# A change to a kernel

A Trainium2 kernel in Tile. Each change is traced through the code before it is run; then its result is given, and at the end why.

## The inputs

From the reference program:

~~~python
D_MODEL = 1024
BATCH = 1
SEQ = 256
DEPTH = 2
DIFF_QK_DIM = 64
DIFF_V_DIM = 2 * DIFF_QK_DIM
N_DIFF_HEADS = (D_MODEL // 2) // DIFF_V_DIM
DIFF_WIDTH = N_DIFF_HEADS * DIFF_V_DIM
SG_GROUP_DIM = 128
N_SG_GROUPS = (D_MODEL // 2) // SG_GROUP_DIM
SG_WIDTH = N_SG_GROUPS * SG_GROUP_DIM
MIX_WIDTH = DIFF_WIDTH + SG_WIDTH
CHUNK = 128
QK_COLS = N_DIFF_HEADS * 2 * DIFF_QK_DIM
IN_COLS = 2 * QK_COLS + DIFF_WIDTH + 2 * SG_WIDTH
ROPE_THETA = 10000.0
Q_BLOCK = 128
N_EXPERT_GROUPS = 4
EXPERTS_PER_GROUP = 8
N_EXPERTS = N_EXPERT_GROUPS * EXPERTS_PER_GROUP
TOP_K_IN_GROUP = 2
D_EXPERT = 512
DEEPNORM_ALPHA = (2.0 * DEPTH) ** 0.25
DEEPNORM_BETA = (8.0 * DEPTH) ** -0.25
LN_EPS = 1e-5
ADA_SCALE = 0.1
kernel_name = "hymba_diffattn_sgmlp_hmoe_deepnorm"
~~~

The reference program's inputs, by name, type and shape:

~~~text
x: float32 [1, 256, 1024]
c: float32 [1, 1024]
w_ada: float32 [2, 1024, 6144]
b_ada: float32 [2, 6144]
w_in: float32 [2, 1024, 2560]
lambda_q1: float32 [2, 64]
lambda_k1: float32 [2, 64]
lambda_q2: float32 [2, 64]
lambda_k2: float32 [2, 64]
subln_g: float32 [2, 128]
sg_ln_g: float32 [2, 4, 128]
sg_ln_b: float32 [2, 4, 128]
w_spatial: float32 [2, 4, 128, 128]
b_spatial: float32 [2, 4, 128]
w_out: float32 [2, 1024, 1024]
ln1_g: float32 [2, 1024]
ln1_b: float32 [2, 1024]
w_group: float32 [2, 1024, 4]
b_group: float32 [2, 4]
w_router: float32 [2, 4, 1024, 8]
b_router: float32 [2, 4, 8]
w_gate: float32 [2, 32, 1024, 512]
w_up: float32 [2, 32, 1024, 512]
w_down: float32 [2, 32, 512, 1024]
ln2_g: float32 [2, 1024]
ln2_b: float32 [2, 1024]
~~~

## The kernel

This version passes the check below. Parts that the changes do not touch are left out, as marked.

~~~python
import math
from contextlib import ExitStack
import concourse.bass as bass
import concourse.tile as tile
from concourse import mybir
from concourse._compat import with_exitstack
F32 = mybir.dt.float32
BF16 = mybir.dt.bfloat16
I32 = mybir.dt.int32
AF = mybir.ActivationFunctionType
ALU = mybir.AluOpType
AX = mybir.AxisListType
PSUM = bass.MemoryType.PSUM
P = 128
SLOTS = 64
RING = 16
EPS = 1e-5
LNEXP = "natural_log_exp_and_others"
OFF = 1024.0
@with_exitstack
def kernel_body(
    ctx: ExitStack,
    tc: tile.TileContext,
    x, c, w_ada, b_ada, w_in, lambda_q1, lambda_k1, lambda_q2, lambda_k2, subln_g,
    sg_ln_g, sg_ln_b, w_spatial, b_spatial, w_out, ln1_g, ln1_b, w_group, b_group,
    w_router, b_router, w_gate, w_up, w_down, ln2_g, ln2_b, rope_cos, rope_sin,
    out,
):
    nc = tc.nc
    V, S, G, T = nc.vector, nc.scalar, nc.gpsimd, nc.tensor
    L = w_in.shape[0]
    D = x.shape[2]
    NT = x.shape[1]
    NTC = NT // P
    KD = D // P
    DE = w_gate.shape[3]
    KF = DE // P
    NE = w_gate.shape[1]
    NG = w_group.shape[2]
    EG = NE // NG
    NQ = NE // 4
    H = 4
    ALPHA = (2.0 * L) ** 0.25
    HALF = D // 2
    ctx.enter_context(tc.manual_schedule())
    ring = ctx.enter_context(tc.tile_pool(name="ring", bufs=RING))
    const = ctx.enter_context(tc.tile_pool(name="const", bufs=1))
    small = ctx.enter_context(tc.tile_pool(name="small", bufs=2))
    rows = ctx.enter_context(tc.tile_pool(name="rows", bufs=2))
    pa = ctx.enter_context(tc.tile_pool(name="pa", bufs=2, space=PSUM))
    py = ctx.enter_context(tc.tile_pool(name="py", bufs=2, space=PSUM))
    pm = ctx.enter_context(tc.tile_pool(name="pm", bufs=2, space=PSUM))
    stream = []
    def add(key, src):
        stream.append((key, src))
    def add_k(keys_srcs):
        for hf in range(2):
            for key, w in keys_srcs:
                add(key + (hf,), w.rearrange("(p k) f -> p k f", k=KD)[:, 4 * hf:4 * hf + 4, :])
    def add_ada(l, qs):
        add_k([(("ada", l, q), w_ada[l][:, q * 512:(q + 1) * 512]) for q in qs])
    def add_in(l, secs):
        for s in secs:
            add_k([(("in", l, s), w_in[l][:, s * 512:(s + 1) * 512])])
    def add_out(l):
        for hf in (1, 0):
            for h in range(2):
                add(("out", l, h, hf), w_out[l][hf * 512:(hf + 1) * 512, h * 512:(h + 1) * 512]
                    .rearrange("(k p) f -> p k f", p=P))
    def add_experts(l):
        for e in range(0, NE, 2):
            for nm, w in (("gate", w_gate), ("up", w_up)):
                add_k([((nm, l, e + j), w[l, e + j]) for j in (0, 1)])
            for h in range(2):
                for j in (0, 1):
                    add(("down", l, e + j, h), w_down[l, e + j][:, h * 512:(h + 1) * 512]
                        .rearrange("(k p) f -> p k f", p=P))
    Q_, K_, V_, U_, VS_ = 0, 1, 2, 3, 4
# ... lines 79 to 93 left out
    held = {}
    done_keys = set()
    pos = {"issued": 0, "done": 0}
    def pump(limit=RING):
        while pos["issued"] < len(stream) and pos["issued"] - pos["done"] < limit:
            key, src = stream[pos["issued"]]
            t = ring.tile([P, 4 * 512], F32, tag="w", name="w_" + "_".join(map(str, key)))
            v = t.rearrange("p (k f) -> p k f", k=4)
            nc.sync.dma_start(v, src)
            held[key] = v
            pos["issued"] += 1
    def done(*keys):
        done_keys.update(keys)
        while pos["done"] < len(stream) and stream[pos["done"]][0] in done_keys:
            held.pop(stream[pos["done"]][0])
            pos["done"] += 1
        pump()
    cT = const.tile([P, KD], F32, name="cT")
    nc.sync.dma_start(cT, c.rearrange("o (p k) -> (o p) k", k=KD))
    X = const.tile([P, NTC, KD, P], F32, name="X")
    hT = const.tile([P, KD, NT], F32, name="hT")
    def Xn(tci, half=None):
        v = X[:, tci] if half is None else X[:, tci, :, half * 64:(half + 1) * 64]
        return v.rearrange("t k p -> t p k")
    badac = const.tile([P, L, 6, KD], F32, name="badac")
    nc.sync.dma_start(badac, b_ada.rearrange("l (s p k) -> p l s k", s=6, k=KD))
    cos = const.tile([P, NTC, 32], F32, name="cos")
    nc.sync.dma_start(cos, rope_cos.rearrange("(c p) f -> p c f", p=P))
    sin = const.tile([P, NTC, 32], F32, name="sin")
# ... lines 123 to 127 left out
    ident = const.tile([P, P], F32, name="ident")
    G.memset(ident, 0.0)
    G.affine_select(ident, ident, pattern=[[-1, P]], base=0, channel_multiplier=1,
                    compare_op=ALU.not_equal, fill=1.0)
    identb = const.tile([P, P], BF16, name="identb")
    V.tensor_copy(identb, ident)
    maskb = const.tile([P, P], BF16, name="maskb")
    G.memset(maskb, 0.0)
    G.affine_select(maskb, maskb, pattern=[[-1, P]], base=0, channel_multiplier=1,
                    compare_op=ALU.is_ge, fill=-3.0e37)
    onesb = const.tile([P, P], BF16, name="onesb")
    G.memset(onesb, 1.0)
    upper = const.tile([P, P], BF16, name="upper")
    G.memset(upper, 1.0)
    G.affine_select(upper, upper, pattern=[[1, P]], base=0, channel_multiplier=-1,
                    compare_op=ALU.is_gt, fill=0.0)
    ones = const.tile([1, P], F32, name="ones")
    G.memset(ones, 1.0)
    iota = const.tile([P, SLOTS], F32, name="iota")
    G.iota(iota, pattern=[[1, SLOTS]], base=-int(OFF), channel_multiplier=0,
           allow_small_or_imprecise_dtypes=True)
    desc = const.tile([P, 8], F32, name="desc")
    G.iota(desc, pattern=[[-1, 8]], base=8, channel_multiplier=0, allow_small_or_imprecise_dtypes=True)
    epsc = const.tile([P, 1], F32, name="epsc")
    G.memset(epsc, EPS)
    dma = G.dma_start
    lncol = const.tile([P, 4, L, KD], F32, name="lncol")
    assert L == 2
    R_LN1G, R_LN1B, R_LN2G, R_LN2B, R_ADA, R_SG, R_BS, NROW = 0, 2, 4, 6, 8, 12, 14, 15
    rw = const.tile([NROW, D], F32, name="rw")
    rws = const.tile([NROW, 1], F32, name="rws")
    G.memset(rws, ALPHA)
    for r in (R_LN2G + L - 1, R_LN2B + L - 1):
        G.affine_select(rws, rws, pattern=[[0, 1]], base=-r, channel_multiplier=1,
                        compare_op=ALU.not_equal, fill=1.0)
    G.affine_select(rws, rws, pattern=[[0, 1]], base=R_ADA - 1, channel_multiplier=-1,
                    compare_op=ALU.is_ge, fill=1.0)
    sublnc = const.tile([P, L], F32, name="sublnc")
    brt = const.tile([NG + NE, L], F32, name="brt")
    selg = const.tile([P, 2], F32, name="selg")
    for i in range(2):
        V.tensor_tensor(selg[:, i:i + 1], ident[:, 64 * i:64 * i + 1], ident[:, 64 * i + 32:64 * i + 33], op=ALU.add)
    wrs = [const.tile([P, KD, NG + NE], F32, name=f"wr{l}") for l in range(L)]
    wTs = [const.tile([P, 4, P], F32, name=f"wT{l}") for l in range(L)]
    lam = const.tile([P, L], F32, name="lam")
    stage = {}
    def lam_init(l):
        return 0.8 - 0.6 * math.exp(-0.3 * l)
    def setup_loads(fp):
        dma(rw[R_LN1G:R_LN1G + L], ln1_g)
        dma(rw[R_LN1B:R_LN1B + L], ln1_b)
        dma(rw[R_LN2G:R_LN2G + L], ln2_g)
        dma(rw[R_LN2B:R_LN2B + L], ln2_b)
        for l in range(L):
            dma(rw[R_ADA + 2 * l:R_ADA + 2 * l + 2], b_ada[l].rearrange("(s d) -> s d", s=6)[2::3])
        dma(rw[R_SG:R_SG + L, 0:512], sg_ln_g.rearrange("l g f -> l (g f)"))
        dma(rw[R_SG:R_SG + L, 512:1024], sg_ln_b.rearrange("l g f -> l (g f)"))
        dma(rw[R_BS:R_BS + 1], b_spatial.rearrange("(o l) g t -> o (l g t)", o=1))
        dma(sublnc, subln_g.rearrange("l (p o) -> p l o", o=1))
        dma(brt[0:NG], b_group.rearrange("l (g o) -> g l o", o=1))
        dma(brt[NG:NG + NE], b_router.rearrange("l g (e o) -> (g e) l o", o=1))
        for i, w in enumerate((ln1_g, ln1_b, ln2_g, ln2_b)):
            dma(lncol[:, i], w.rearrange("l (p k) -> p l k", k=KD))
        lst = fp.tile([1, 2, 512], F32, tag="zv", name="lamst")
        lamv = lst[:, 0, :].rearrange("o (l v f) -> o l v f", l=L, v=4)
        for i, w in enumerate((lambda_q1, lambda_k1, lambda_q2, lambda_k2)):
            dma(lamv[:, :, i, :], w.rearrange("(o l) f -> o l f", o=1))
        stage["lam"] = lst
        for l in range(L):
            wsp = fp.tile([P, 4, P], F32, tag="e", name=f"wsp{l}")
            dma(wsp, w_spatial[l].rearrange("g t s -> t g s"))
            G.affine_select(wsp, wsp, pattern=[[0, 4], [-1, P]], base=0, channel_multiplier=1,
                            compare_op=ALU.is_ge, fill=0.0)
            stage["w", l] = wsp
        for l in range(L):
            st = fp.tile([P, 3 * P], F32, tag="aT", name=f"rst{l}")
            rg = st[:, 0:KD * NG].rearrange("p (k g) -> p k g", g=NG)
            dma(rg, w_group[l].rearrange("(p k) g -> p k g", k=KD))
            G.tensor_copy(wrs[l][:, :, 0:NG], rg)
            rr = st[:, P:P + KD * NE].rearrange("p (g k e) -> p g k e", g=NG, e=EG)
            dma(rr, w_router[l].rearrange("g (p k) e -> p g k e", k=KD))
            G.tensor_copy(wrs[l][:, :, NG:].rearrange("p k (g e) -> p g k e", g=NG), rr)
    def setup_compute():
        for l in range(L):
            wsp = stage.pop(("w", l))
            ps = pm.tile([P, 4, P], F32, tag="m", name=f"wTps{l}")
            for g in range(4):
                T.transpose(ps[:, g, :], wsp[:, g, :], ident)
            V.tensor_copy(wTs[l], ps)
        lst = stage.pop("lam")
        lamv = lst[:, 0, :].rearrange("o (l v f) -> o l v f", l=L, v=4)
        pr = lst[:, 1, 0:L * P].rearrange("o (l v f) -> o l v f", l=L, v=2)
        V.tensor_tensor(pr, lamv[:, :, 0::2, :], lamv[:, :, 1::2, :], op=ALU.mult)
        sm = const.tile([1, L, 2], F32, name="lamsm")
        V.tensor_reduce(sm, pr, axis=AX.X, op=ALU.add)
        ex = const.tile([1, L, 2], F32, name="lamex")
        S.activation(ex, sm, AF.Exp)
        lr = const.tile([1, L], F32, name="lamrow")
        V.tensor_tensor(lr, ex[:, :, 1], ex[:, :, 0], op=ALU.subtract)
        for l in range(L):
            V.tensor_scalar_add(lr[:, l:l + 1], lr[:, l:l + 1], -lam_init(l))
        ps = pm.tile([P, 512], F32, tag="m", name="lamps")
        T.matmul(ps[:, 0:L], ones, lr, start=True, stop=True)
        V.tensor_copy(lam, ps[:, 0:L])
    def spread(ps, r, c0, start, stop):
        T.matmul(ps, ident[0:NROW, r:r + 1].to_broadcast([NROW, P]), rw[:, c0:c0 + 512],
                 start=start, stop=stop)
    csl = const.tile([P, KD], F32, name="csl")
    S.activation(csl, cT, AF.Silu)
    csw = const.tile([P, KD, 32], F32, name="csw")
    V.tensor_copy(csw, csl.unsqueeze(2).to_broadcast([P, KD, 32]))
    S.preload_act_table_set(LNEXP)
    modc = const.tile([P, L, 4, KD], F32, name="modc")
    def ada_add(l, first, raw):
        src = 0 if first == 0 else 3
        V.tensor_tensor(modc[:, l, first:first + 2, :], raw, badac[:, l, src:src + 2, :], op=ALU.add)
    def ada_cols(l, first, base, pool):
        ps = pa.tile([P, 512], F32, tag="a", name=f"ada{l}_{base}")
        for k in range(KD):
            for j in range(4):
                T.matmul(ps[32 * j:32 * j + 32], csw[:, k, :], held["ada", l, base + j, k // 4][:, k % 4, :],
                         start=(k == 0), stop=(k == KD - 1))
            if k % 4 == 3:
                done(*[("ada", l, base + j, k // 4) for j in range(4)])
        r = pool.tile([P, 512], F32, tag="t2", name=f"adar{l}_{first}")
        S.copy(r, ps)
        raw = small.tile([P, 2, KD], F32, tag="adaraw", name=f"adaraw{l}_{first}")
        for k0 in (0, 4):
            tp = pm.tile([64, 4, 2, 2, 32], F32, tag="m", name="adaT")
# ... lines 257 to 262 left out
    def ada_cols_first(l, first, base, pool, x_in):
        raw = small.tile([P, 2, KD], F32, tag="adaraw", name=f"adaraw{l}_{first}")
        for q in range(4):
            ps = pa.tile([P, 512], F32, tag="a", name=f"ada{l}_{base}_{q}")
            for hf in range(2):
                w = held["ada", l, base + q, hf]
                for j in range(4):
                    T.matmul(ps[32 * j:32 * j + 32], csw[:, 4 * hf + j, :], w[:, j, :],
                             start=(hf == 0), stop=(hf == 1))
                done(("ada", l, base + q, hf))
            r = pool.tile([P, 512], F32, tag="t2", name=f"adar{l}_{first}_{q}")
            S.copy(r, ps)
            h = q % 2
            if q == 2:
                x_in()
            for k0 in (0, 4):
                tp = pm.tile([64, 4, 4, 32], F32, tag="m", name="adaT")
                for k in range(4):
                    T.transpose(tp[:, k].rearrange("p j c -> p (j c)"), r[:, k0 + k::KD], ident)
                V.tensor_reduce(raw[64 * h:64 * h + 64, q // 2, k0:k0 + 4], tp[:, :, :, 0], axis=AX.X, op=ALU.add)
        ada_add(l, first, raw)
    def gate_row(l, base, which, pool):
        ps = pa.tile([P, 512], F32, tag="a", name=f"gate{l}_{base}")
        row = ident[0:NROW, R_ADA + 2 * l + which // 3:R_ADA + 2 * l + which // 3 + 1].to_broadcast([NROW, 32])
        for i in range(2):
            T.matmul(ps[64 * i:64 * i + 32], row, rw[:, i * 512:(i + 1) * 512], start=True, stop=False)
        for k in range(0, KD, 2):
            for i in range(2):
                w = held["ada", l, base + i, k // 4]
                for j in range(2):
                    p0 = 64 * i + 32 * j
                    T.matmul(ps[p0:p0 + 32], csw[:, k + j, :], w[:, (k + j) % 4, :],
                             start=(k == 0 and j == 1), stop=(k == KD - 2))
            if k % 4 == 2:
                done(*[("ada", l, base + i, k // 4) for i in range(2)])
        r = pool.tile([P, 512], F32, tag="t2", name=f"gr{l}_{which}")
        S.copy(r, ps)
        full = rows.tile([P, D], F32, tag="row", name=f"gt{l}_{which}")
        for h in range(2):
            ps2 = pm.tile([P, 512], F32, tag="m", name="gtps")
            T.matmul(ps2, selg[:, h:h + 1].to_broadcast([P, P]), r, start=True, stop=True)
            V.tensor_scalar_add(full[:, h * 512:(h + 1) * 512], ps2, 1.0)
        return full
    def rescale_step(h, r, op):
        ps = pm.tile([P, 512], F32, tag="m", name="rsps")
        spread(ps, r, h * 512, True, True)
        for tci in range(NTC):
            V.tensor_tensor(Xn(tci, h), Xn(tci, h), ps.rearrange("t (p k) -> t p k", k=KD), op=op)
    def rescale(rg, rb):
        for h in range(2):
            rescale_step(h, rg, ALU.mult)
            rescale_step(h, rb, ALU.add)
    def affine_cols(l, sub):
        gc = small.tile([P, KD], F32, tag=f"gc{sub}", name=f"gc{l}_{sub}")
        bc = small.tile([P, KD], F32, tag=f"bc{sub}", name=f"bc{l}_{sub}")
        sh, sc = modc[:, l, 2 * sub, :], modc[:, l, 2 * sub + 1, :]
        V.tensor_scalar_add(gc, sc, 1.0)
        if sub == 0 and l == 0:
            V.tensor_copy(bc, sh)
            return gc, bc
        g, b = (lncol[:, 0, l], lncol[:, 1, l]) if sub else (lncol[:, 2, l - 1], lncol[:, 3, l - 1])
        V.tensor_tensor(bc, b, gc, op=ALU.mult)
        V.tensor_tensor(bc, bc, sh, op=ALU.add)
        V.tensor_tensor(gc, gc, g, op=ALU.mult)
        return gc, bc
    def rstd_of(dst, v, scale, shape, nm):
        ve = small.tile(shape, F32, tag="rs_v" + nm, name="rsv")
        V.tensor_scalar(ve, v, scale, EPS, op0=ALU.mult, op1=ALU.add)
        y = small.tile(shape, F32, tag="rs_y" + nm, name="rsy")
        S.activation(y, ve, AF.Ln)
        S.activation(y, y, AF.Exp, scale=-0.5)
        t = small.tile(shape, F32, tag="rs_t" + nm, name="rst")
        if shape[1] == 1:
            V.scalar_tensor_tensor(t, y, ve, y, op0=ALU.mult, op1=ALU.mult)
        else:
            V.tensor_tensor(t, y, y, op=ALU.mult)
            V.tensor_tensor(t, t, ve, op=ALU.mult)
        V.tensor_scalar(t, t, -0.5, 1.5, op0=ALU.mult, op1=ALU.add)
        V.tensor_tensor(dst, y, t, op=ALU.mult)
    def mean_rstd(st):
        mv = small.tile([P, 2], F32, tag="mv", name="mv")
        V.bn_aggr(mv, st)
        rs = small.tile([P, 1], F32, tag="rs", name="rs")
        rstd_of(rs, mv[:, 1:2], 1.0, [P, 1], "ln")
        return mv[:, 0:1], rs
    def normalise(tci):
        st = small.tile([P, 2, 6], F32, tag="bnst", name="bnst")
        flat = X[:, tci].rearrange("t k p -> t (k p)")
        for h in range(2):
            V.bn_stats(st[:, h, :], flat[:, h * 512:(h + 1) * 512])
        mu, rs = mean_rstd(st)
        V.tensor_scalar(flat, flat, mu, rs, op0=ALU.subtract, op1=ALU.mult)
    def normalise_psum(tci, ps):
        st = small.tile([P, 2, 6], F32, tag="bnst", name="bnst")
        for h in range(2):
            V.bn_stats(st[:, h, :], ps[:, h, :])
        mu, rs = mean_rstd(st)
        nm = small.tile([P, 1], F32, tag="nm", name="nm")
        V.scalar_tensor_tensor(nm, mu, -1.0, rs, op0=ALU.mult, op1=ALU.mult)
        S.activation(Xn(tci, 1), ps[:, 1, :].rearrange("t (p k) -> t p k", k=KD), AF.Identity, scale=rs, bias=nm)
        V.tensor_scalar(Xn(tci, 0), ps[:, 0, :].rearrange("t (p k) -> t p k", k=KD), mu, rs,
                        op0=ALU.subtract, op1=ALU.mult)
    def make_hT(gc, bc, tci):
        for kk in range(0, KD, 4):
            ps = pm.tile([P, 4, P], F32, tag="m", name="hTps")
            for k in range(4):
                T.transpose(ps[:, k, :], X[:, tci, kk + k, :], ident)
            for i in range(4):
                k = kk + i
                dst = hT[:, k, tci * P:(tci + 1) * P]
                if i % 2 == 0:
                    V.tensor_scalar(dst, ps[:, i, :], gc[:, k:k + 1], bc[:, k:k + 1], op0=ALU.mult, op1=ALU.add)
                else:
                    S.activation(dst, ps[:, i, :], AF.Identity, scale=gc[:, k:k + 1], bias=bc[:, k:k + 1])
    def section(l, s, tci):
        ps = pa.tile([P, 512], F32, tag="a", name=f"sec{l}_{s}_{tci}")
        for k in range(KD):
            T.matmul(ps, hT[:, k, tci * P:(tci + 1) * P], held["in", l, s, k // 4][:, k % 4, :],
                     start=(k == 0), stop=(k == KD - 1))
            if tci == NTC - 1 and k % 4 == 3:
                done(("in", l, s, k // 4))
        return ps
    def mixing(l, fp, y_prev):
        gc, bc = affine_cols(l, 0)
        if l > 0:
            gt1 = gate_row(l, 4, 2, fp)
        for tci in range(NTC):
            if l > 0:
                normalise_psum(tci, y_prev[tci])
            make_hT(gc, bc, tci)
            if tci == 0:
                q0 = section(l, Q_, 0)
        if l == 0:
            for tci in range(NTC):
                G.tensor_scalar_mul(X[:, tci], X[:, tci], ALPHA)
        qk = fp.tile([P, 2, H, NT], F32, tag="qk", name="qk")
        wT = wTs[l]
        rq = {}
        def rope(ps, which, tci):
            pv = ps.rearrange("t (m h f) -> t m h f", h=2, f=32)
            a = fp.tile([P, 8, 2, 32], F32, tag="t2", name="ropea")
            b = fp.tile([P, 8, 2, 32], F32, tag="t2", name="ropeb")
            cb = cos[:, tci, :].unsqueeze(1).to_broadcast([P, 16, 32])
            sb = sin[:, tci, :].unsqueeze(1).to_broadcast([P, 8, 32])
            V.tensor_tensor(a.rearrange("t m h f -> t (m h) f"), ps.rearrange("t (m f) -> t m f", f=32), cb,
                            op=ALU.mult)
            V.tensor_tensor(b[:, :, 0, :], pv[:, :, 1, :], sb, op=ALU.mult)
            V.tensor_tensor(b[:, :, 1, :], pv[:, :, 0, :], sb, op=ALU.mult)
            V.tensor_tensor(a[:, :, 0, :], a[:, :, 0, :], b[:, :, 0, :], op=ALU.subtract)
            V.tensor_tensor(a[:, :, 1, :], a[:, :, 1, :], b[:, :, 1, :], op=ALU.add)
            rq[which, tci] = a.rearrange("t m h f -> t (m h f)")
        def qk_T(which, tci):
            a = rq.pop((which, tci))
            ps = pm.tile([P, H, P], F32, tag="m", name="qkTps")
            for h in range(H):
                T.transpose(ps[:, h, :], a[:, h * P:(h + 1) * P], ident)
            S.copy(qk[:, which, :, tci * P:(tci + 1) * P], ps)
        zv = fp.tile([P, NTC, 512], F32, tag="zv", name="zv")
        def vs_part(tci):
            ps = section(l, VS_, tci)
            S.activation(zv[:, tci, :], ps, AF.Gelu)
        def vs_norm():
            mv = small.tile([P, NTC, 4, 2], F32, tag="sgmv", name="sgmv")
            for tci in range(NTC):
                for g in range(4):
                    st = small.tile([P, 6], F32, tag="sgst", name="sgst")
                    V.bn_stats(st, zv[:, tci, g * P:(g + 1) * P])
                    V.bn_aggr(mv[:, tci, g, :], st)
            rs = small.tile([P, NTC, 4], F32, tag="sgrs", name="sgrs")
            rstd_of(rs.rearrange("p c g -> p (c g)"), mv[:, :, :, 1].rearrange("p c g -> p (c g)"), 1.0,
                    [P, NTC * 4], "sg")
            for tci in range(NTC):
                for g in range(4):
                    z = zv[:, tci, g * P:(g + 1) * P]
                    V.tensor_scalar(z, z, mv[:, tci, g, 0:1], rs[:, tci, g:g + 1], op0=ALU.subtract, op1=ALU.mult)
            for c0, op in ((0, ALU.mult), (512, ALU.add)):
                ps = pm.tile([P, 512], F32, tag="m", name="sgps")
                spread(ps, R_SG + l, c0, True, True)
                for tci in range(NTC):
                    V.tensor_tensor(zv[:, tci, :], zv[:, tci, :], ps, op=op)
        kcols = [(0, P), (P, 3 * P)]
        es = {}
        def scores(h):
            s_ps = py.tile([P, 2, 512], F32, tag="s", name=f"s{h}")
            for qc in range(2):
                c0, c1 = kcols[qc]
                for m in range(2):
                    T.matmul(s_ps[:, m, c0:c1], qk[64 * m:64 * m + 64, 0, h, qc * P:(qc + 1) * P],
                             qk[64 * m:64 * m + 64, 1, h, 0:(qc + 1) * P], start=True, stop=True)
                for m in range(2):
                    T.matmul(s_ps[:, m, c1 - P:c1], identb, maskb, start=False, stop=True,
                             skip_group_check=True)
            mx = small.tile([P, 2, 2], F32, tag="mx", name="mx")
            e = fp.tile([P, 2, 3 * P], F32, tag="e", name=f"e{h}")
            sm = small.tile([P, 2, 2], F32, tag="smx", name="smx")
            for qc in range(2):
                c0, c1 = kcols[qc]
                V.tensor_reduce(mx[:, qc, :], s_ps[:, :, c0:c1], axis=AX.X, op=ALU.max)
            V.tensor_scalar_mul(mx, mx, -0.125)
            for qc in range(2):
                c0, c1 = kcols[qc]
                for m in range(2):
                    S.activation(e[:, m, c0:c1], s_ps[:, m, c0:c1], AF.Exp, scale=0.125,
                                 bias=mx[:, qc, m:m + 1], accum_out=sm[:, qc, m:m + 1])
            V.reciprocal(sm, sm)
            V.tensor_scalar_mul(sm[:, :, 1], sm[:, :, 1], lam[:, l:l + 1])
            for qc in range(2):
                c0, c1 = kcols[qc]
                V.tensor_scalar_mul(e[:, 0, c0:c1], e[:, 0, c0:c1], sm[:, qc, 0:1])
                V.scalar_tensor_tensor(e[:, 0, c0:c1], e[:, 1, c0:c1], sm[:, qc, 1:2], e[:, 0, c0:c1],
                                       op0=ALU.mult, op1=ALU.add)
            es[h] = e
        aTs = {}
        def a_T(h):
            e = es.pop(h)
            ps = pm.tile([P, 3, P], F32, tag="m", name="aTps")
            for i in range(3):
                T.transpose(ps[:, i, :], e[:, 0, i * P:(i + 1) * P], ident)
            t = fp.tile([P, 3, P], F32, tag="aT", name=f"aT{h}")
            V.tensor_copy(t, ps)
            aTs[h] = t
        def att(qc, vv):
            o_ps = pa.tile([P, 512], F32, tag="a", name=f"att{qc}")
            ov = o_ps.rearrange("t (h d) -> t h d", h=H)
            for h in range(H):
                vh = slice(h * P, (h + 1) * P)
                if qc == 0:
                    T.matmul(ov[:, h, :], aTs[h][:, 0, :], vv[:, 0, vh], start=True, stop=True)
                else:
                    T.matmul(ov[:, h, :], aTs[h][:, 1, :], vv[:, 0, vh], start=True, stop=False)
                    T.matmul(ov[:, h, :], aTs[h][:, 2, :], vv[:, 1, vh], start=False, stop=True)
            return ov
        def att_norm(ov, qc):
            ss = small.tile([P, H], F32, tag="attss", name="attss")
            at = fp.tile([P, H, P], F32, tag="t2", name=f"at{qc}")
            for h in range(H):
                S.activation(at[:, h, :], ov[:, h, :], AF.Square, accum_out=ss[:, h:h + 1])
            rs = small.tile([P, H], F32, tag="attrs", name="attrs")
            rstd_of(rs, ss, 1.0 / P, [P, H], "at")
            V.tensor_tensor(at, ov, rs.unsqueeze(2).to_broadcast([P, H, P]), op=ALU.mult)
            return at
        def att_T(qc, at):
            ps = pm.tile([P, H, P], F32, tag="m", name="attT")
            for h in range(H):
                T.transpose(ps[:, h, :], at[:, h, :], ident)
            V.tensor_scalar(cat[:, :, qc * P:(qc + 1) * P], ps, sublnc[:, l:l + 1], 1.0 - lam_init(l),
                            op0=ALU.mult, op1=ALU.mult)
        def spatial():
            ps = py.tile([P, 2, 512], F32, tag="s", name="mix")
            for n in range(NTC):
                spread(ps[:, n, :], R_BS, l * 512, True, True)
                for g in range(4):
                    T.matmul(ps[:, n, g * P:(g + 1) * P], zv[:, n, g * P:(g + 1) * P], wT[:, g, :],
                             start=False, stop=True, skip_group_check=True)
                zn = zu[:, :, n * P:(n + 1) * P]
                V.tensor_tensor(zn, zn, ps[:, n, :].rearrange("c (g t) -> c g t", g=4), op=ALU.mult)
        zu = fp.tile([P, 4, NT], F32, tag="zu", name="zu")
        def u_part(g):
            ps = pa.tile([P, 512], F32, tag="a", name=f"u{g}")
            for k in range(KD):
                T.matmul(ps[:, 0:NT], held["in", l, U_, k // 4][:, k % 4, g * P:(g + 1) * P], hT[:, k, :],
                         start=(k == 0), stop=(k == KD - 1))
                if g == 3 and k % 4 == 3:
                    done(("in", l, U_, k // 4))
            S.activation(zu[:, g, :], ps[:, 0:NT], AF.Gelu)
        q1 = section(l, Q_, 1)
        rope(q0, 0, 0)
        qk_T(0, 0)
        rope(q1, 0, 1)
        if l == 0:
            V.tensor_scalar_mul(rw, rw, rws)
            gt1 = gate_row(l, 4, 2, fp)
        k0 = section(l, K_, 0)
        qk_T(0, 1)
        rope(k0, 1, 0)
        if l == 0:
            setup_compute()
        k1 = section(l, K_, 1)
        qk_T(1, 0)
        rope(k1, 1, 1)
        vs_part(0)
        qk_T(1, 1)
        vs_part(1)
        S.preload_act_table_set(LNEXP)
        u_part(0)
        vs_norm()
        u_part(1)
        u_part(2)
        u_part(3)
        S.preload_act_table_set(LNEXP)
        spatial()
        scores(0)
        scores(1)
        vv = fp.tile([P, NTC, 512], F32, tag="zv", name="vv")
        S.copy(vv[:, 0, :], section(l, V_, 0))
        a_T(0)
        scores(2)
        if l > 0:
            rescale_step(0, R_LN2G + l - 1, ALU.mult)
            rescale_step(0, R_LN2B + l - 1, ALU.add)
        a_T(1)
        scores(3)
        S.copy(vv[:, 1, :], section(l, V_, 1))
        if l + 1 < L:
            ada_cols(l + 1, 0, 0, fp)
        a_T(2)
        if l > 0:
            rescale_step(1, R_LN2G + l - 1, ALU.mult)
            rescale_step(1, R_LN2B + l - 1, ALU.add)
        a_T(3)
        cat = fp.tile([P, H, NT], F32, tag="qk", name="cat")
        ovs = [att(qc, vv) for qc in range(2)]
        o_ps = [py.tile([P, 2, 512], F32, tag="s", name=f"wo{tci}") for tci in range(NTC)]
        def wo(tci, h, hf):
            w = held["out", l, h, hf]
            for kk in range(4):
                T.matmul(o_ps[tci][:, h, :], (cat, zu)[hf][:, kk, tci * P:(tci + 1) * P], w[:, kk, :],
                         start=(hf == 1 and kk == 0), stop=(hf == 0 and kk == 3))
            if tci == NTC - 1:
                done(("out", l, h, hf))
# ... lines 583 to 587 left out
        for tci in range(NTC):
            for h in range(2):
                wo(tci, h, 0)
                residual(tci, h, o_ps[tci][:, h, :], gt1, fp)
            normalise(tci)
    def residual(tci, h, ps, gt, pool):
        t = pool.tile([P, 512], F32, tag="t2", name="res")
        V.tensor_tensor(t, ps, gt[:, h * 512:(h + 1) * 512], op=ALU.mult)
        xv = Xn(tci, h)
        V.tensor_tensor(xv, xv, t.rearrange("t (p k) -> t p k", k=KD), op=ALU.add)
    def one_hot_max(lg, n, nm):
        shape = [P, NTC, n]
        m = small.tile([P, NTC, 1], F32, tag="ohm" + nm, name="ohm" + nm)
        V.tensor_reduce(m, lg, axis=AX.X, op=ALU.max)
        oh = small.tile(shape, F32, tag="oh" + nm, name="oh" + nm)
        V.tensor_tensor(oh, lg, m.to_broadcast(shape), op=ALU.is_equal)
        V.tensor_tensor(oh, oh, desc[:, 0:n].unsqueeze(1).to_broadcast(shape), op=ALU.mult)
        f = small.tile([P, NTC, 1], F32, tag="ohf" + nm, name="ohf" + nm)
        V.tensor_reduce(f, oh, axis=AX.X, op=ALU.max)
        V.tensor_tensor(oh, oh, f.to_broadcast(shape), op=ALU.is_equal)
        return m, oh
    def routing(l, wr, fp):
        ada_cols(l, 2, 6, fp)
        gc, bc = affine_cols(l, 1)
        for tci in range(NTC):
            make_hT(gc, bc, tci)
        NL = NG + NE
        ps = pa.tile([P, 512], F32, tag="a", name="rt")
        for k in range(KD):
            T.matmul(ps[0:NL, 0:NT], wr[:, k, :], hT[:, k, :], start=(k == 0), stop=(k == KD - 1))
        lgT = fp.tile([NL, NT], F32, tag="zu", name="lgT")
        V.tensor_scalar_add(lgT, ps[0:NL, 0:NT], brt[:, l:l + 1])
        ps2 = pa.tile([P, 512], F32, tag="a", name="rt2")
        for tci in range(NTC):
            T.transpose(ps2[:, tci * NL:(tci + 1) * NL], lgT[:, tci * P:(tci + 1) * P], ident[0:NL, 0:NL])
        lg = small.tile([P, NTC, NL], F32, tag="lg", name="lg", bufs=1)
        V.tensor_copy(lg.rearrange("p c n -> p (c n)"), ps2[:, 0:NTC * NL])
        gt2 = gate_row(l, 10, 5, fp)
        gl = lg[:, :, 0:NG]
        gm, goh = one_hot_max(gl, NG, "g")
        ge = small.tile([P, NTC, NG], F32, tag="ge", name="ge")
        V.tensor_tensor(ge, gl, gm.to_broadcast([P, NTC, NG]), op=ALU.subtract)
        S.activation(ge, ge, AF.Exp)
        gp = small.tile([P, NTC, 1], F32, tag="gp", name="gp")
        V.tensor_reduce(gp, ge, axis=AX.X, op=ALU.add)
        V.reciprocal(gp, gp)
        sh4 = [P, NTC, NG, EG]
        big = small.tile(sh4, F32, tag="big", name="big", bufs=1)
        for tci in range(NTC):
            V.tensor_tensor(big[:, tci], lg[:, tci, NG:].rearrange("p (g e) -> p g e", g=NG),
                            goh[:, tci, :].unsqueeze(2).to_broadcast([P, NG, EG]), op=ALU.mult)
        sel = small.tile([P, NTC, EG], F32, tag="sel", name="sel")
        V.tensor_reduce(sel, big.rearrange("p c g e -> p c e g"), axis=AX.X, op=ALU.add)
        m1, o1 = one_hot_max(sel, EG, "a")
        V.scalar_tensor_tensor(sel, o1, -3.0e38, sel, op0=ALU.mult, op1=ALU.add)
        m2, o2 = one_hot_max(sel, EG, "b")
        d = small.tile([P, NTC, 1], F32, tag="dd", name="dd")
        V.tensor_tensor(d, m2, m1, op=ALU.subtract)
        S.activation(d, d, AF.Exp)
        w1 = small.tile([P, NTC, 1], F32, tag="w1", name="w1")
        V.tensor_scalar_add(w1, d, 1.0)
        V.reciprocal(w1, w1)
        V.tensor_tensor(w1, w1, gp, op=ALU.mult)
        w2 = small.tile([P, NTC, 1], F32, tag="w2", name="w2")
        V.tensor_tensor(w2, w1, d, op=ALU.mult)
        both = small.tile([P, NTC, EG], F32, tag="both", name="both")
        V.tensor_tensor(both, o1, o2, op=ALU.add)
        V.tensor_tensor(o1, o1, w1.to_broadcast([P, NTC, EG]), op=ALU.mult)
        V.tensor_tensor(o2, o2, w2.to_broadcast([P, NTC, EG]), op=ALU.mult)
        V.tensor_tensor(o1, o1, o2, op=ALU.add)
        comb = small.tile(sh4, F32, tag="comb", name="comb")
        mk = small.tile(sh4, BF16, tag="mk", name="mk")
        for tci in range(NTC):
            gb_ = goh[:, tci, :].unsqueeze(2).to_broadcast([P, NG, EG])
            V.tensor_tensor(mk[:, tci], gb_, both[:, tci, :].unsqueeze(1).to_broadcast([P, NG, EG]), op=ALU.mult)
            V.tensor_tensor(comb[:, tci], gb_, o1[:, tci, :].unsqueeze(1).to_broadcast([P, NG, EG]), op=ALU.mult)
        mkf = mk.rearrange("p c g e -> p c (g e)")
        ps3 = pa.tile([P, 512], F32, tag="a", name="rt3")
        pos_ps = ps3[:, 0:NTC * NE].rearrange("p (c e) -> p c e", e=NE)
        T.matmul(pos_ps[:, 0, :], upper, mkf[:, 0, :], start=True, stop=True)
        T.matmul(pos_ps[:, 1, :], upper, mkf[:, 1, :], start=True, stop=False)
        T.matmul(pos_ps[:, 1, :], onesb, mkf[:, 0, :], start=False, stop=True)
        cnt_ps = ps3[:, 128:128 + NE]
        T.matmul(cnt_ps, onesb, mkf[:, 0, :], start=True, stop=False)
        T.matmul(cnt_ps, onesb, mkf[:, 1, :], start=False, stop=True)
        posm = small.tile([P, NTC, NE], F32, tag="posm", name="posm")
        V.scalar_tensor_tensor(posm, mkf, -OFF, pos_ps, op0=ALU.mult, op1=ALU.add)
        ovc = small.tile([P, NTC, NE], F32, tag="ovc", name="ovc")
        V.tensor_scalar(ovc, pos_ps, float(SLOTS), None, op0=ALU.is_ge)
        V.tensor_tensor(ovc, ovc, comb.rearrange("p c g e -> p c (g e)"), op=ALU.mult)
        cm = small.tile([P, 1], F32, tag="cm", name="cm")
        V.tensor_reduce(cm, cnt_ps, axis=AX.X, op=ALU.max)
        ci = small.tile([P, 1], I32, tag="ci", name="ci")
        V.tensor_copy(ci, cm)
        return gc, bc, comb.rearrange("p c g e -> p c (g e)"), posm, ovc, ci, gt2
    def experts(l, gc, bc, comb, posm, gt2, mp):
        Gs, Ws, XTs = {}, {}, {}
        def selection(q):
            g = mp.tile([P, NTC, 4 * SLOTS], F32, tag="G", name=f"G{q}")
            for tci in range(NTC):
                sh = [P, 4, SLOTS]
                V.tensor_tensor(g[:, tci, :].rearrange("p (e s) -> p e s", s=SLOTS), iota.unsqueeze(1).to_broadcast(sh),
                                posm[:, tci, 4 * q:4 * q + 4].unsqueeze(2).to_broadcast(sh), op=ALU.is_equal)
            Gs[q] = g
        def weights(q):
            w = mp.tile([P, NTC, 4 * SLOTS], F32, tag="W", name=f"W{q}")
            for tci in range(NTC):
                sh = [P, 4, SLOTS]
                V.tensor_tensor(w[:, tci, :].rearrange("p (e s) -> p e s", s=SLOTS),
                                Gs[q][:, tci, :].rearrange("p (e s) -> p e s", s=SLOTS),
                                comb[:, tci, 4 * q:4 * q + 4].unsqueeze(2).to_broadcast(sh), op=ALU.mult)
            Ws[q] = w
        def gather(q):
            g = Gs[q]
            for j in range(2):
                XTs[2 * q + j] = mp.tile([P, KD, P], F32, tag="XT", name=f"XT{2 * q + j}", bufs=3)
            for kk in range(0, KD, 2):
                ps = pm.tile([P, 2, 2, P], F32, tag="m", name="gps")
# ... lines 706 to 709 left out
                for k in (kk, kk + 1):
                    for j in range(2):
                        dst = XTs[2 * q + j][:, k, :]
                        if j == 0:
                            V.tensor_scalar(dst, ps[:, k - kk, j, :], gc[:, k:k + 1], bc[:, k:k + 1],
                                            op0=ALU.mult, op1=ALU.add)
                        else:
                            S.activation(dst, ps[:, k - kk, j, :], AF.Identity,
                                         scale=gc[:, k:k + 1], bias=bc[:, k:k + 1])
        y = [py.tile([P, 2, 512], F32, tag="s", name=f"y{tci}") for tci in range(NTC)]
        wts, eos = {}, {}
        def proj(i, nm):
            xt = XTs[i]
            ps = pa.tile([P, 512], F32, tag="a", name=f"{nm}{i}")
            for k in range(KD):
                for j in range(2):
                    T.matmul(ps[64 * j:64 * j + 64], xt[:, k, 64 * j:64 * j + 64],
                             held[nm, l, 2 * i + j, k // 4][:, k % 4, :], start=(k == 0), stop=(k == KD - 1))
                if k % 4 == 3:
                    done(*[(nm, l, 2 * i + j, k // 4) for j in range(2)])
            return ps
        def scatter(i):
            wt, eo = wts.pop(i), eos.pop(i)
            for tci in range(NTC):
                for h in range(2):
                    T.matmul(y[tci][:, h, :], wt[:, tci, :], eo[:, h, :],
                             start=(i == 0), stop=(i == NE // 2 - 1))
        def add_x():
            for tci in range(NTC):
                for h in range(2):
                    T.matmul(y[tci][:, h, :], ident, Xn(tci, h), start=False, stop=False)
        def w_T(i):
            w = Ws[i // 2]
            ps = pm.tile([P, NTC, P], F32, tag="m", name="wtps")
            for tci in range(NTC):
                T.transpose(ps[:, tci, :], w[:, tci, (i % 2) * P:(i % 2 + 1) * P], ident)
            t = mp.tile([P, NTC, P], F32, tag="wt", name=f"wt{i}", bufs=1)
            S.copy(t, ps)
            wts[i] = t
# ... lines 749 to 751 left out
        for i in range(NE // 2):
            gps = proj(i, "gate")
            sg = mp.tile([P, 512], F32, tag="sg", name=f"sg{i}", bufs=1)
            S.activation(sg, gps, AF.Silu)
            ups = proj(i, "up")
            XTs.pop(i)
            a = mp.tile([P, 512], F32, tag="a", name=f"act{i}", bufs=1)
            V.tensor_tensor(a, sg, ups, op=ALU.mult)
# ... lines 760 to 768 left out
            ps = pm.tile([P, KF, P], F32, tag="m", name="atps")
            for kk in range(KF):
                T.transpose(ps[:, kk, :], a[:, kk * P:(kk + 1) * P], ident)
            aT = mp.tile([P, KF, P], F32, tag="aT", name=f"eaT{i}", bufs=1)
            V.tensor_copy(aT, ps)
            eo = mp.tile([P, 2, 512], F32, tag="eo", name=f"eo{i}", bufs=1)
            for h in range(2):
                ps = pm.tile([P, 512], F32, tag="m", name="dps")
                for kk in range(KF):
                    for j in range(2):
                        T.matmul(ps[64 * j:64 * j + 64], aT[:, kk, 64 * j:64 * j + 64],
                                 held["down", l, 2 * i + j, h][:, kk, :],
                                 start=(kk == 0), stop=(kk == KF - 1))
                V.tensor_tensor(eo[:, h, :], ps, gt2[:, h * 512:(h + 1) * 512], op=ALU.mult)
                done(*[("down", l, 2 * i + j, h) for j in range(2)])
            eos[i] = eo
            if i == NE // 2 - 3:
                rescale(R_LN1G + l, R_LN1B + l)
                if l + 1 == L:
                    for nm, r in (("g", R_LN2G), ("b", R_LN2B)):
                        if nm == "g":
                            fin[nm] = rows.tile([P, D], F32, tag="row", name="fing")
                        else:
                            fin[nm] = mp.tile([P, D], F32, tag="fin", name="finb", bufs=1)
                        for h in range(2):
                            ps = pm.tile([P, 512], F32, tag="m", name="finps")
# ... lines 795 to 799 left out
        scatter(NE // 2 - 1)
        return y
    def spill(l, ovc, ci, gt, y, mp):
        n = nc.values_load(ci[0:1, 0:1], min_val=0, max_val=NT)
        with tc.If(n > SLOTS):
# ... lines 805 to 807 left out
            with tc.For_i(0, NE, 1) as e:
                for kk in range(KF):
                    f0 = kk * P
                    wg = mp.tile([P, KD, P], F32, tag="XT", name="ovg", bufs=3)
                    G.dma_start(wg, w_gate[l][bass.ds(e, 1), :, f0:f0 + P].rearrange(
                        "o (p k) f -> p (o k) f", k=KD))
                    wu = mp.tile([P, KD, P], F32, tag="XT", name="ovu", bufs=3)
                    G.dma_start(wu, w_up[l][bass.ds(e, 1), :, f0:f0 + P].rearrange(
                        "o (p k) f -> p (o k) f", k=KD))
                    wd = mp.tile([P, D], F32, tag="eo", name="ovd", bufs=1)
                    G.dma_start(wd, w_down[l][bass.ds(e, 1), f0:f0 + P, :].rearrange("o p f -> p (o f)"))
                    gps = pa.tile([P, 512], F32, tag="a", name="ovgp")
                    ups = pa.tile([P, 512], F32, tag="a", name="ovup")
# ... lines 821 to 823 left out
                    aT = mp.tile([P, NT], F32, tag="sg", name="ova", bufs=1)
                    S.activation(aT, gps[:, 0:NT], AF.Silu)
                    V.tensor_tensor(aT, aT, ups[:, 0:NT], op=ALU.mult)
                    for tci in range(NTC):
                        for h in range(2):
                            T.matmul(y[tci][:, h, :], aT[:, tci * P:(tci + 1) * P], wd[:, h * 512:(h + 1) * 512],
                                     start=(kk == 0), stop=(kk == KF - 1))
                for tci in range(NTC):
                    for h in range(2):
                        t = mp.tile([P, 512], F32, tag="t2", name="ovt")
                        V.tensor_scalar_mul(t, y[tci][:, h, :], ovc[:, tci, bass.ds(e, 1)])
                        V.tensor_tensor(t, t, gt[:, h * 512:(h + 1) * 512], op=ALU.mult)
                        xv = Xn(tci, h)
                        V.tensor_tensor(xv, xv, t.rearrange("t (p k) -> t p k", k=KD), op=ALU.add)
            for tci in range(NTC):
                for h in range(2):
# ... lines 840 to 842 left out
    for l in range(L):
        with tc.tile_pool(name=f"front{l}", bufs=2) as fp0:
            class FP:
                bufs = {"t2": 3, "qk": 1, "zv": 1, "e": 2, "aT": 4, "zu": 1}
                def tile(self, shape, dt, tag, name, bufs=None):
                    return fp0.tile(shape, dt, tag=tag, name=name + f"_{l}", bufs=bufs or self.bufs[tag])
            fp = FP()
            if l == 0:
                setup_loads(fp)
                def x_in():
                  for tci in range(NTC):
                    xn = hT.rearrange("p k t -> p (k t)")[:, tci * D:(tci + 1) * D]
                    (V.tensor_copy if tci else S.copy)(X[:, tci], xn.rearrange("t (p k) -> t k p", k=KD))
                ada_cols_first(0, 0, 0, fp, x_in)
            mixing(l, fp, y)
            gc, bc, comb, posm, ovc, ci, gt2 = routing(l, wrs[l], fp)
        with tc.tile_pool(name=f"moe{l}", bufs=2) as mp0:
            class MP:
                bufs = {"t2": 1, "G": 1, "W": 1}
                def tile(self, shape, dt, tag, name, bufs=None):
                    return mp0.tile(shape, dt, tag=tag, name=name + f"_{l}", bufs=bufs or self.bufs[tag])
            mp = MP()
            y = experts(l, gc, bc, comb, posm, gt2, mp)
            spill(l, ovc, ci, gt2, y, mp)
            S.preload_act_table_set(LNEXP)
            if l + 1 == L:
                for tci in range(NTC):
                    st = small.tile([P, 2, 6], F32, tag="bnst", name="bnst")
# ... lines 871 to 873 left out
                    for h in range(2):
                        o = mp.tile([P, 512], F32, tag=("sg", "a")[h], name=f"o{tci}{h}", bufs=1)
                        c0 = slice(h * 512, (h + 1) * 512)
                        V.scalar_tensor_tensor(o, y[tci][:, h, :], mu, fin["g"][:, c0], op0=ALU.subtract, op1=ALU.mult)
                        V.scalar_tensor_tensor(o, o, rs, fin["b"][:, c0], op0=ALU.mult, op1=ALU.add)
                        (nc.sync if h else S).dma_start(out[0, tci * P:(tci + 1) * P, c0], o)
_INS = ['x', 'c', 'w_ada', 'b_ada', 'w_in', 'lambda_q1', 'lambda_k1', 'lambda_q2', 'lambda_k2', 'subln_g',
        'sg_ln_g', 'sg_ln_b', 'w_spatial', 'b_spatial', 'w_out', 'ln1_g', 'ln1_b', 'w_group', 'b_group',
        'w_router', 'b_router', 'w_gate', 'w_up', 'w_down', 'ln2_g', 'ln2_b']
_OUTS = [((1, 256, 1024), 'float32')]
def _rope_tables(seq, dim):
    import numpy as _np
    inv = 1.0 / (_np.float32(10000.0) ** (_np.arange(0, dim, 2, dtype=_np.float32) / _np.float32(dim)))
    ang = _np.arange(seq, dtype=_np.float32)[:, None] * inv[None, :].astype(_np.float32)
    return _np.cos(ang).astype(_np.float32), _np.sin(ang).astype(_np.float32)
def kernel(**inputs):
    import numpy as _np
# ... lines 891 to 896 left out
    def take(name, a):
        arrays[f"in_{name}_dram"] = a
        args.append(nc.dram_tensor(f"in_{name}_dram", a.shape, _mybir.dt.from_np(a.dtype),
                                   kind="ExternalInput").ap())
# ... lines 901 to 905 left out
    for i, (shape, dtype) in enumerate(_OUTS):
        args.append(nc.dram_tensor(f"out_{i}_dram", shape, _mybir.dt.from_np(_np.dtype(dtype)),
# ... lines 908 to 910 left out
    r = _run(nc, [arrays], core_ids=[0])
    return r.results[0]["out_0_dram"]
~~~

## The check

Each version is built for the chip and then run in the instruction-level simulator with its race detector on. The run must end, and the outputs must be finite and agree with the reference within bounds. A version can fail by a data race, a semaphore race, a deadlock, NaN or inf, wrong values, a read of memory that it has not written, or a refusal by the build. The simulator fills memory that was never written with NaN and refuses most reads of bytes that still belong to an earlier tile. Tile gives a tile its slot at its first write; tiles of one tag take their slots in the order in which the code first writes them, while other ready work may be reordered; a deadlock over slots is found when the kernel is built.

## Change 1, to the kernel above

~~~diff
--- before.py
+++ after.py
@@ -188,11 +188,11 @@
         dma(brt[NG:NG + NE], b_router.rearrange("l g (e o) -> (g e) l o", o=1))
         for i, w in enumerate((ln1_g, ln1_b, ln2_g, ln2_b)):
             dma(lncol[:, i], w.rearrange("l (p k) -> p l k", k=KD))
-        lst = fp.tile([1, 2, 512], F32, tag="zv", name="lamst")
-        lamv = lst[:, 0, :].rearrange("o (l v f) -> o l v f", l=L, v=4)
-        for i, w in enumerate((lambda_q1, lambda_k1, lambda_q2, lambda_k2)):
-            dma(lamv[:, :, i, :], w.rearrange("(o l) f -> o l f", o=1))
-        stage["lam"] = lst
+        for l in range(L):
+            lst = fp.tile([1, 3 * P], F32, tag="aT", name=f"lamst{l}")
+            for i, w in enumerate((lambda_q1, lambda_k1, lambda_q2, lambda_k2)):
+                dma(lst[:, i * 64:(i + 1) * 64], w[l:l + 1, :])
+            stage["lam", l] = lst
         for l in range(L):
             wsp = fp.tile([P, 4, P], F32, tag="e", name=f"wsp{l}")
             dma(wsp, w_spatial[l].rearrange("g t s -> t g s"))
@@ -214,12 +214,13 @@
             for g in range(4):
                 T.transpose(ps[:, g, :], wsp[:, g, :], ident)
             V.tensor_copy(wTs[l], ps)
-        lst = stage.pop("lam")
-        lamv = lst[:, 0, :].rearrange("o (l v f) -> o l v f", l=L, v=4)
-        pr = lst[:, 1, 0:L * P].rearrange("o (l v f) -> o l v f", l=L, v=2)
-        V.tensor_tensor(pr, lamv[:, :, 0::2, :], lamv[:, :, 1::2, :], op=ALU.mult)
         sm = const.tile([1, L, 2], F32, name="lamsm")
-        V.tensor_reduce(sm, pr, axis=AX.X, op=ALU.add)
+        for l in range(L):
+            lst = stage.pop(("lam", l))
+            lamv = lst[:, 0:2 * P].rearrange("o (v f) -> o v f", v=4)
+            pr = lst[:, 2 * P:].rearrange("o (v f) -> o v f", v=2)
+            V.tensor_tensor(pr, lamv[:, 0::2, :], lamv[:, 1::2, :], op=ALU.mult)
+            V.tensor_reduce(sm[:, l, :], pr, axis=AX.X, op=ALU.add)
         ex = const.tile([1, L, 2], F32, name="lamex")
         S.activation(ex, sm, AF.Exp)
         lr = const.tile([1, L], F32, name="lamrow")
@@ -281,7 +282,7 @@
                     T.transpose(tp[:, k].rearrange("p j c -> p (j c)"), r[:, k0 + k::KD], ident)
                 V.tensor_reduce(raw[64 * h:64 * h + 64, q // 2, k0:k0 + 4], tp[:, :, :, 0], axis=AX.X, op=ALU.add)
         ada_add(l, first, raw)
-    def gate_row(l, base, which, pool):
+    def gate_sum(l, base, which):
         ps = pa.tile([P, 512], F32, tag="a", name=f"gate{l}_{base}")
         row = ident[0:NROW, R_ADA + 2 * l + which // 3:R_ADA + 2 * l + which // 3 + 1].to_broadcast([NROW, 32])
         for i in range(2):
@@ -295,6 +296,8 @@
                              start=(k == 0 and j == 1), stop=(k == KD - 2))
             if k % 4 == 2:
                 done(*[("ada", l, base + i, k // 4) for i in range(2)])
+        return ps
+    def gate_finish(l, which, ps, pool):
         r = pool.tile([P, 512], F32, tag="t2", name=f"gr{l}_{which}")
         S.copy(r, ps)
         full = rows.tile([P, D], F32, tag="row", name=f"gt{l}_{which}")
@@ -385,7 +388,7 @@
     def mixing(l, fp, y_prev):
         gc, bc = affine_cols(l, 0)
         if l > 0:
-            gt1 = gate_row(l, 4, 2, fp)
+            gt1 = gate_finish(l, 2, gate_sum(l, 4, 2), fp)
         for tci in range(NTC):
             if l > 0:
                 normalise_psum(tci, y_prev[tci])
@@ -531,12 +534,10 @@
         rope(q1, 0, 1)
         if l == 0:
             V.tensor_scalar_mul(rw, rw, rws)
-            gt1 = gate_row(l, 4, 2, fp)
+            gt1 = gate_finish(l, 2, gate_sum(l, 4, 2), fp)
         k0 = section(l, K_, 0)
         qk_T(0, 1)
         rope(k0, 1, 0)
-        if l == 0:
-            setup_compute()
         k1 = section(l, K_, 1)
         qk_T(1, 0)
         rope(k1, 1, 1)
@@ -550,6 +551,8 @@
         u_part(2)
         u_part(3)
         S.preload_act_table_set(LNEXP)
+        if l == 0:
+            setup_compute()
         spatial()
         scores(0)
         scores(1)
@@ -622,7 +625,7 @@
             T.transpose(ps2[:, tci * NL:(tci + 1) * NL], lgT[:, tci * P:(tci + 1) * P], ident[0:NL, 0:NL])
         lg = small.tile([P, NTC, NL], F32, tag="lg", name="lg", bufs=1)
         V.tensor_copy(lg.rearrange("p c n -> p (c n)"), ps2[:, 0:NTC * NL])
-        gt2 = gate_row(l, 10, 5, fp)
+        gsum = gate_sum(l, 10, 5)
         gl = lg[:, :, 0:NG]
         gm, goh = one_hot_max(gl, NG, "g")
         ge = small.tile([P, NTC, NG], F32, tag="ge", name="ge")
@@ -670,6 +673,7 @@
         cnt_ps = ps3[:, 128:128 + NE]
         T.matmul(cnt_ps, onesb, mkf[:, 0, :], start=True, stop=False)
         T.matmul(cnt_ps, onesb, mkf[:, 1, :], start=False, stop=True)
+        gt2 = gate_finish(l, 5, gsum, fp)
         posm = small.tile([P, NTC, NE], F32, tag="posm", name="posm")
         V.scalar_tensor_tensor(posm, mkf, -OFF, pos_ps, op0=ALU.mult, op1=ALU.add)
         ovc = small.tile([P, NTC, NE], F32, tag="ovc", name="ovc")
~~~

### Trace

1. Hunks in order.
   - `setup_loads`: one `lamst` of `[1, 2, 512]`, tag "zv", becomes two of `[1, 3 * P]`, tag "aT", filled by eight small DMAs.
   - `setup_compute`: products and reductions run per layer, keyed `("lam", l)`.
   - `gate_row` is split into `gate_sum` (PSUM tile, pa tag "a") and `gate_finish` (S.copy to tag "t2", then pm tag "m" and rows tag "row").
   - `mixing`: both gt1 calls become finish(sum). `setup_compute()` moves from after `rope(k0, 1, 0)` to after the second `preload_act_table_set`, before `spatial()`.
   - `routing`: `gate_sum` stays where `gate_row` was; `gate_finish` comes after the `cnt_ps` matmuls.

2. Shapes of the lambda staging. The old view `"o (l v f) -> o l v f", l=L, v=4` over 512 elements gives f = 64, so each lambda is `[2, 64]`. The new source `w[l:l+1, :]` is [1, 64] and the destination `lst[:, i*64:(i+1)*64]` is [1, 64]. i = 0 fills 0:64 and i = 3 fills 192:256. `lst[:, 0:2 * P]` is exactly those 256 elements, viewed as v = 4. `lst[:, 2 * P:]` is 256:384, viewed as two rows of 64. The product reads q1,q2 (`0::2`) and k1,k2 (`1::2`), both [1, 2, 64], and writes 256:384, apart from its inputs. All bytes read are written first: 0:256 by DMA, 256:384 by the multiply before the reduce.

3. Reduction. `sm[:, l, :]` is [1, 2]; reducing [1, 2, 64] along X gives [1, 2]. l = 0 and l = 1 fill all four elements before `S.activation(ex, sm, AF.Exp)`. Entry [l, 0] is q1·k1 and [l, 1] is q2·k2, as in the old order, so `lr` keeps its sign. The operands start at partition 0 in SBUF, so the quadrant warning of the Trainium skill's VectorE page is not triggered. Within one engine that page also says the DRAIN emitted after every DVE op does not order a read after a write; here the dependence passes through tracked tiles, for which Tile emits the semaphores.

4. Slots of "aT", 4 of them in the front pool. First writes: lamst0, lamst1, rst0, rst1. That is exactly four, so no setup load waits for a slot. Would a fifth writer come too early? The next is `aT0` in `a_T(0)`, after `setup_compute()` in code; the last reader of lamst0 is the l = 0 reduce on Vector, that of lamst1 the l = 1 reduce, and rst0 and rst1 are last read by `G.tensor_copy` in setup. Each later writer depends only on readers that stand earlier in the code. Width is 384 floats for all of them, so the slot size does not grow.

5. Slot of "zv", 1 buffer. `zv` is first written by `vs_part(0)`, now before `setup_compute()`. With lamst still in "zv" this would wait for a reader that stands later. The new tag "aT" removes that holder: "zv" now sees only zv, then vv. vv is first written after `spatial()`, the last reader of zv. No cycle.

6. Slots of "e", 2 buffers. wsp0 and wsp1 hold both until the transposes in `setup_compute()`. Is an "e" tile written between the old place and the new one? `rope`, `section`, `qk_T`, `vs_part`, the printed lines of `vs_norm`, and `u_part` use t2, pa, qk, zv, small, pm and zu. The first "e" writer is the Exp of `scores(0)`, after `setup_compute()` and `spatial()`. So wsp releases in time.

7. Consumers of what `setup_compute` produces. `wTs[l]` is read only through `wT` in `spatial()`, which follows it directly. `lam[:, l:l + 1]` is read in `scores`, later still. Nothing in the moved-over stretch reads either. The Exp comes after `S.preload_act_table_set(LNEXP)`, and that set holds exp per the ScalarE page of the Trainium skill. The new neighbours on Tensor are the matmuls of `u_part(3)` before and `spread` after; wTps and lamps are separate pm tiles, copied out by Vector at once, so the two pm slots turn over.

8. gt1 calls. `gate_finish(l, 2, gate_sum(l, 4, 2), fp)` runs the old body in the old order: `which` = 2 gives row R_ADA + 2l, the ring `done` calls are in `gate_sum` unchanged, and r and full have the same tags. Argument order (l, which, ps, pool) matches the definition.

9. PSUM in routing, pa "a" with 2 slots. Printed order: rt takes slot A, rt2 slot B, the gate tile A after `lgT` was formed from rt, rt3 slot B after the copy of rt2 to `lg`. The gate tile is still held in A while rt3 is in B. Is a third pa tile asked for before `gate_finish`? Between the two calls only rt3 appears. The next pa tile is the first `proj` in `experts`, after S.copy of the gate has released A and posm, ovc and cm have read B. Two slots suffice.
   The gate's accumulation groups end inside `gate_sum`, and rt3 is in another bank, so no `start` there clears the gate's written bits.

10. Order across engines at the late finish. Tensor: gate matmuls, the `upper`/`onesb` matmuls waiting on `mk` from Vector, then `gtps` waiting on S.copy. Scalar: Exp of `d` (waits on Vector's subtract), then S.copy of the gate. Vector: the chain to `mk` and `comb`, then `tensor_scalar_add` on `gtps`, then `posm`. Vector before that add needs nothing from `gate_finish`, so no cycle. The weights' ring slots are freed by the matmuls in `gate_sum`, before any late wait.
    `rows` has 2 buffers: gt1 of this layer was last read in `residual`, and gt2 takes the other slot. `gate_finish` runs inside `routing`, while the front pool is open, so "t2" is legal. Partitions of r read by `selg` are all written: gate rows 0:32, 32:64, 64:96, 96:128 get k pairs with j = 0 and 1. Row start: j = 0 opens by the `row` matmul at 64i, j = 1 by `start=(k == 0 and j == 1)`; unchanged.

11. Left-out lines: parts of ada_cols, vs_norm, experts, spill, rstd_of, gather and kernel; nothing is concluded from them.

12. Weighing. No step left a fault standing. The riskiest new access is the write of `zv` by `vs_part(0)` ahead of the moved `setup_compute()`; `lst = fp.tile([1, 3 * P], F32, tag="aT", ...)` closes it, with exactly four "aT" first writes before `a_T(0)`. Second is the gate sum held across rt3, closed by two pa slots. The forecast is that the version will pass.

Verdict before the run: it passes the check (chance of passing: 93 in 100).

### Result

The version passed the check.

## Why change 1 passed

A near version deadlocked:

~~~text
DeadlockException: Deadlock detected!
Tile zv_0_380 (needed by I-509, InstActivation from kernel.py::425) is waiting for a slot of tag 'zv' of pool 'front0' (bufs=1); all of that tag's slots are held by lamst_0_195.
Tile u0_531 (needed by I-532, InstMatmult from kernel.py::525) is waiting for a slot of tag 'a' of pool 'pa' (bufs=2); all of that tag's slots are held by sec0_4_0_500, sec0_4_1_516.
[cut]
~~~

From that version to this one:

~~~diff
--- before.py
+++ after.py
@@ -189,9 +189,9 @@
         for i, w in enumerate((ln1_g, ln1_b, ln2_g, ln2_b)):
             dma(lncol[:, i], w.rearrange("l (p k) -> p l k", k=KD))
-        lst = fp.tile([1, 2, 512], F32, tag="zv", name="lamst")
-        lamv = lst[:, 0, :].rearrange("o (l v f) -> o l v f", l=L, v=4)
-        for i, w in enumerate((lambda_q1, lambda_k1, lambda_q2, lambda_k2)):
-            dma(lamv[:, :, i, :], w.rearrange("(o l) f -> o l f", o=1))
-        stage["lam"] = lst
+        for l in range(L):
+            lst = fp.tile([1, 3 * P], F32, tag="aT", name=f"lamst{l}")
+            for i, w in enumerate((lambda_q1, lambda_k1, lambda_q2, lambda_k2)):
+                dma(lst[:, i * 64:(i + 1) * 64], w[l:l + 1, :])
+            stage["lam", l] = lst
         for l in range(L):
             wsp = fp.tile([P, 4, P], F32, tag="e", name=f"wsp{l}")
@@ -215,10 +215,11 @@
                 T.transpose(ps[:, g, :], wsp[:, g, :], ident)
             V.tensor_copy(wTs[l], ps)
-        lst = stage.pop("lam")
-        lamv = lst[:, 0, :].rearrange("o (l v f) -> o l v f", l=L, v=4)
-        pr = lst[:, 1, 0:L * P].rearrange("o (l v f) -> o l v f", l=L, v=2)
-        V.tensor_tensor(pr, lamv[:, :, 0::2, :], lamv[:, :, 1::2, :], op=ALU.mult)
         sm = const.tile([1, L, 2], F32, name="lamsm")
-        V.tensor_reduce(sm, pr, axis=AX.X, op=ALU.add)
+        for l in range(L):
+            lst = stage.pop(("lam", l))
+            lamv = lst[:, 0:2 * P].rearrange("o (v f) -> o v f", v=4)
+            pr = lst[:, 2 * P:].rearrange("o (v f) -> o v f", v=2)
+            V.tensor_tensor(pr, lamv[:, 0::2, :], lamv[:, 1::2, :], op=ALU.mult)
+            V.tensor_reduce(sm[:, l, :], pr, axis=AX.X, op=ALU.add)
         ex = const.tile([1, L, 2], F32, name="lamex")
         S.activation(ex, sm, AF.Exp)
~~~

The easy place to break is the move of `setup_compute()` from before `vs_part(0)` to after `u_part(3)`. Tag "zv" has one buffer, and zv's first write is the Gelu in `vs_part(0)`. A lambda stage in "zv" would keep that slot until the multiply and reduce in `setup_compute()`, which now stand later. In the kernel before the change, lamst also sat in "zv", but `setup_compute()` came before `vs_part(0)`, and that order protected it.

The line that keeps the version right is `lst = fp.tile([1, 3 * P], F32, tag="aT", name=f"lamst{l}")`. "aT" has four buffers; lamst0, lamst1, rst0 and rst1 fill them, and the fifth first write, in `a_T(0)`, comes after `setup_compute()`.

The near version still had `tag="zv", name="lamst"`. Its message says zv waits for the "zv" slot held by lamst, and u0 waits for a "pa" slot held by the two sections `sec0_4_0` and `sec0_4_1`, which the waiting Gelus would read. The uncut part names the cycle's start; that its rest runs from u0 to `setup_compute()` behind it is likely. The rule, a slot at first write and first writes of a tag in code order, comes from the check's statement; the holder comes from the message.

The trace in hindsight. The forecast was right. Step 5 decided it: it foresaw that, with lamst left in "zv", the write of zv would wait for a reader that stands later, and the near version's message confirms that wait and its holder. Step 4 supplies the count, four "aT" first writes for four buffers before `a_T(0)`, and it recounts correctly. Step 11's list is wrong against the printed code: `vs_norm` and `rstd_of` are printed in full, and the cuts in `mixing`, in the setup at the top and in the last loop are not named; step 6's "the printed lines of `vs_norm`" shares the slip, without harm to its conclusion. The pass settles, for the simulator, the doubts on the late `gate_finish` in steps 9 and 10 and on the "e" slots in step 6. Step 11 rightly drew nothing from the left-out lines, and no marked cut stands between the old and new places of `setup_compute()` or between `gate_sum` and `gate_finish` in `routing`; step 9's naming of the next pa tile, after `gate_finish`, crosses cuts in `experts`. Nothing about the chip is settled; not run.

To carry over. When a reader of staged data is moved later, list each tag its staging tiles hold and count that tag's first writes up to the reader against its buffers; if the staging moves to another tag, count that tag's first writes up to the reader against its buffers too.
